# A change to a kernel

A Trainium2 kernel in raw Bass. Each change is traced through the code before it is run; then its result is given, and at the end why.

## The inputs

From the reference program:

~~~python
D_MODEL = 1024
BATCH = 1
SEQ = 512
DEPTH = 2
CHUNK = 64
RMS_EPS = 1e-6
SSM_GROUP = 16
SSM_WIDTH = D_MODEL // 4
SSM_GROUPS = SSM_WIDTH // SSM_GROUP
SSM_STATE = 64
GMLP_HEADS = 4
GMLP_HEAD_DIM = 64
GMLP_WIDTH = GMLP_HEADS * GMLP_HEAD_DIM
GMLP_BLOCK = 128
ATT_HEADS = 8
ATT_HEAD_DIM = 64
ATT_WIDTH = ATT_HEADS * ATT_HEAD_DIM
KV_RANK = 128
IDX_HEADS = 4
IDX_DIM = 64
TOPK_MAX = 256
Q_BLOCK = 128
MIX_WIDTH = SSM_WIDTH + GMLP_WIDTH + ATT_WIDTH
IN_SIZES = (SSM_WIDTH, GMLP_WIDTH, GMLP_WIDTH, ATT_WIDTH, KV_RANK, IDX_HEADS * IDX_DIM, IDX_DIM, IDX_HEADS)
IN_WIDTH = sum(IN_SIZES)
IN_SPLITS = [sum(IN_SIZES[:i + 1]) for i in range(len(IN_SIZES) - 1)]
PEER_HEADS = 8
PEER_KEY_DIM = 128
PEER_N_KEYS = 128
PEER_N_EXPERTS = PEER_N_KEYS * PEER_N_KEYS
PEER_TOPK = 16
PEER_TOKEN_BLOCK = 128
kernel_name = "hybrid_s5_gmlp_dsa_peer_adaln"
~~~

The reference program's inputs, by name, type and shape:

~~~text
x: float32 [1, 512, 1024]
c: float32 [1, 1024]
norm1_g: float32 [2, 1024]
norm2_g: float32 [2, 1024]
w_mod: float32 [2, 1024, 6144]
b_mod: float32 [2, 6144]
w_in: float32 [2, 1024, 1732]
ssm_a_re_log: float32 [2, 16, 64]
ssm_a_im: float32 [2, 16, 64]
ssm_b_re: float32 [2, 16, 64, 16]
ssm_b_im: float32 [2, 16, 64, 16]
ssm_c_re: float32 [2, 16, 16, 64]
ssm_c_im: float32 [2, 16, 16, 64]
ssm_d: float32 [2, 256]
ssm_log_dt: float32 [2, 16]
ssm_w_glu: float32 [2, 256, 256]
ssm_b_glu: float32 [2, 256]
gmlp_w_sp: float32 [2, 4, 128, 128]
gmlp_b_sp: float32 [2, 4, 128]
kv_norm_g: float32 [2, 128]
w_uk: float32 [2, 8, 64, 128]
w_uv: float32 [2, 8, 128, 64]
w_out: float32 [2, 1024, 1024]
peer_w_q: float32 [2, 1024, 1024]
peer_k1: float32 [2, 128, 64]
peer_k2: float32 [2, 128, 64]
peer_u: float32 [2, 16384, 1024]
peer_v: float32 [2, 16384, 1024]
final_g: float32 [1024]
~~~

## The kernel

This version passes the check below. Parts that the changes do not touch are left out, as marked.

~~~python
import math
from contextlib import ExitStack
import concourse.bass as bass
from concourse import mybir
F32 = mybir.dt.float32
I32 = mybir.dt.int32
U32 = mybir.dt.uint32
ALU = mybir.AluOpType
ACT = mybir.ActivationFunctionType
AXX = mybir.AxisListType.X
D = 1024
T = 128
SEQ = 512
NB = SEQ // T
DEPTH = 2
# ... lines 16 to 18 left out
AH, AHD, RANK = 8, 64, 128
IH = 4
TOPK = 128
# ... lines 22 to 29 stand in the diff
NEG = -1e30
GONE = -3e38
GELU_A, GELU_S = 0.044715, math.sqrt(2.0 / math.pi)
# ... lines 33 to 44 stand in the diff
    n = (DOTS_FIRST if is_first(b) else DOTS)[stage]
    return n if i is None else n[i]
# ... lines 47 to 57 stand in the diff
    with ctx:
        def sb(name, cols, dt=F32, rows=128):
# ... lines 60 to 66 stand in the diff
        wk = sb("wk", 4 * D)
# ... lines 68 to 86 stand in the diff
        sm = pr[:, 0:40 * 8]
# ... lines 88 to 91 left out
        py = ps("py", D)
        pj = [ps("pj0", 512), ps("pj1", 512)]
        pw = ps("pw", 4 * 512)
        x_mid = nc.dram_tensor("x_mid", [SEQ, D], F32, kind="Internal").ap()
        x_mix = nc.dram_tensor("x_mix", [SEQ, D], F32, kind="Internal").ap()
        ux = A["peer_u"].rearrange("l e d -> (l e) d")
        vx = A["peer_v"].rearrange("l e d -> (l e) d")
        def col(i, n=1):
            return cols[:, i:i + n]
        SS1, RS1, SS2, RS2, B128, LIMP, PCOL, HALF, ODD = range(9)
        V5, R5, MU, DEN, NM, RD, WSC, DSK, BGH, CACT, EVEN = 9, 14, 19, 23, 31, 39, 47, 51, 53, 55, 63
        S = {n: ctx.enter_context(nc.semaphore(n)) for n in NAMES}
        nums = sorted(s.num for s in S.values())
# ... lines 105 to 126 stand in the diff
                eng.dma_start(dst, src, allow_slow_non_contiguous=True).then_inc(S["params"], 16)
                npar[0] += 1
# ... lines 129 to 148 left out
            par(wuv[:, :].rearrange("p (h d) -> p h d", h=8), A["w_uv"][l].rearrange("h r d -> r h d"))
# ... lines 150 to 156 stand in the diff
        @block.gpsimd
        def _(pool):
# ... lines 159 to 167 left out
            pool.iota(wk[:, 512:528].bitcast(I32), pattern=[[1, 16]], base=0, channel_multiplier=0).then_inc(consts, 1)
# ... lines 169 to 216 stand in the diff
                        e = spread[0]
# ... lines 218 to 224 stand in the diff
                def copy(dst, src, sem):
                    a.activation(dst, src, ACT.Copy).then_inc(S[sem], 1)
                def modulation(n0, n1):
# ... lines 228 to 245 stand in the diff
                    for n in range(4):
# ... lines 247 to 258 stand in the diff
                                     scale=0.5, bias=col(BGH + j)).then_inc(S["z_th"], 1)
# ... lines 260 to 263 left out
                    for n in range(2):
                        a.wait_ge(S["qa_ps"], n + 1)
                        a.activation(hh[:, n * 512:(n + 1) * 512], pj[n][:, :], ACT.Copy,
                                     scale=AHD ** -0.5).then_inc(S["qa_sb"], 1)
# ... lines 268 to 301 left out
                    for n in range(2):
                        a.wait_ge(S["pq_ps"], n + 1)
                        copy(pr[:, n * 512:(n + 1) * 512], pj[n][:, :], "pq_sb")
                        if n == 0:
# ... lines 306 to 342 stand in the diff
                def turn(dst, src, last=None):
                    m = t.transpose(dst, src, ident[:, :])
                    if last:
                        m.then_inc(S[last], 1)
# ... lines 347 to 355 left out
                def modulation(n0, n1, crep):
                    for n in range(n0, n1):
                        wt = weights()
                        if n >= 2:
                            t.wait_ge(S["mod_sb"], n - 1)
                        for k in range(KT):
                            t.matmul(pj[n % 2][:, :], crep[:, k * 128:(k + 1) * 128], wt[:, k * 512:(k + 1) * 512],
# ... lines 363 to 370 stand in the diff
                        t.wait_ge(S["b_loaded"], 16)
                        modulation(0, MOD_EARLY - 1, mixT)
                        t.wait_ge(S["e_ready"], 1)
# ... lines 374 to 378 left out
                        for h in range(4):
                            turn(pw[:, 1024 + h * 128:1152 + h * 128], wk[:, 2048 + h * 128:2176 + h * 128])
# ... lines 381 to 386 stand in the diff
                             "hT_ps" if k % 4 == 3 else None)
                    t.wait_ge(S["hT_sb"], 2)
# ... lines 389 to 398 left out
                    wt = weights()
# ... lines 400 to 405 stand in the diff
                        mm = across(pj[1][:, 256 + f * 128:384 + f * 128], wt, 512, 256 + f * 128, 128)
                    mm.then_inc(S["proj_ps"], 1)
                    t.wait_ge(S["proj_sb"], 1)
                    for ri, BB in enumerate((BBre, BBim)):
                        for j in range(2):
                            for q in range(4):
                                mm = t.matmul(pw[:, q * 512 + ri * 256 + j * 128:q * 512 + ri * 256 + (j + 1) * 128],
# ... lines 413 to 423 stand in the diff
                    across(pj[1][:, 0:128], wt, gc, 0, 128)
# ... lines 425 to 430 stand in the diff
                        for q in range(4):
                            m = q * 2 + j
                            dst = pj[0][32 * q:32 * q + 32, j * 128:(j + 1) * 128]
                            cs = slice(j * 128 + 32 * q, j * 128 + 32 * q + 32)
# ... lines 435 to 441 stand in the diff
                        t.matmul(dst, wk[:, 1024 + h * 64:1088 + h * 64], wsT[:, h * 128:(h + 1) * 128], start=True, stop=False)
                        mm = t.matmul(dst, ones[0:1, 0:64], bsp[0:1, h * 128:(h + 1) * 128], start=False, stop=True)
                    mm.then_inc(S["g_ps"], 1)
# ... lines 445 to 450 stand in the diff
                            mm = t.matmul(pj[0][:, 256 + jo * 128:384 + jo * 128],
# ... lines 452 to 454 left out
                    t.wait_ge(S["bu_used"], 1)
                    for h in range(IH):
                        lo = 64 * (h % 2)
                        at = 1408 if h < 2 else 1536
# ... lines 459 to 514 left out
                        mm.then_inc(S["out_ps"], 1)
# ... lines 516 to 522 stand in the diff
                    for n in range(2):
# ... lines 524 to 526 left out
                        mm.then_inc(S["pq_ps"], 1)
                        mix(mix_by(b, "queries", n))
                    t.wait_ge(S["pq_sb"], 2)
                    for half in range(2):
                        for f in range(PH):
# ... lines 532 to 541 stand in the diff
        def _(v):
# ... lines 543 to 549 left out
            v.tensor_copy(col(ODD), it[:, 1:2]).then_inc(consts, 1)
# ... lines 551 to 557 stand in the diff
                    ins.then_inc(S["chain"], 1)
                    v.wait_ge(S["chain"], chained[0])
                def note(ins):
                    chained[0] += 1
                    ins.then_inc(S["chain"], 1)
# ... lines 563 to 588 stand in the diff
                    link(v.tensor_scalar(dst.bitcast(I32), bits, -1.0, float(0x5f3759df), ALU.mult, ALU.add))
# ... lines 590 to 731 left out
                    v.tensor_copy(m8[:, :], mag).then_inc(S["e_ready"], 1)
# ... lines 733 to 752 left out
                def gained(i, gain, count):
                    v.scalar_tensor_tensor(mod(i), mod(i), 1.0, gain, ALU.add, ALU.mult).then_inc(S["gained"], 1)
# ... lines 755 to 765 stand in the diff
                    else:
                        link(v.tensor_scalar(col(B128), col(B128), 128.0, None, ALU.add))
# ... lines 768 to 774 stand in the diff
                    bre, bim = pq[:, :, 0, :], pq[:, :, 1, :]
# ... lines 776 to 783 left out
                    v.tensor_tensor(q4(t4), bre, sinq, ALU.mult).then_inc(S["bu_used"], 1)
# ... lines 785 to 803 left out
                    v.tensor_tensor(state[:, 8:16], last(t2), last(t4), ALU.add).then_inc(S["prods"], 1)
# ... lines 805 to 834 left out
                    v.tensor_tensor(yt, yt, y, ALU.mult).then_inc(S["glu_in"], 1)
                    v.wait_ge(S["glu_th"], 1)
# ... lines 837 to 850 stand in the diff
                    note(v.tensor_scalar(am, nd0[:, :], col(LIMP), NEG, ALU.is_ge, ALU.mult))
# ... lines 852 to 859 left out
# ... lines 860 to 868 stand in the diff
                        v.wait_ge(S["mod_sb"], 10)
                        v.wait_ge(S["gain2_in"], 16)
# ... lines 871 to 876 left out
                    for h in range(AH):
# ... lines 878 to 884 left out
# ... lines 885 to 899 stand in the diff
# ... lines 900 to 904 left out
# ... lines 905 to 910 stand in the diff
                    settled()
# ... lines 912 to 917 stand in the diff
# ... lines 918 to 927 left out
                    for h in range(PH):
# ... lines 929 to 941 stand in the diff
                    e1, e2 = hT[:, 512:640], hT[:, 640:768]
# ... lines 943 to 952 left out
                    for src, half, dst in ((af, 0, e1), (bf, 1, e2)):
                        link(v.tensor_tensor(eq, src.unsqueeze(2).broadcast_to([128, 128, 16]),
                                             iota16[:, :].unsqueeze(1).broadcast_to([128, 128, 16]), ALU.is_equal))
# ... lines 956 to 981 stand in the diff
                        xn = wk[:, D:2 * D]
# ... lines 983 to 985 left out
                        rsqrt(col(RS1), col(SS1), it[:, 2:3])
# ... lines 987 to 996 stand in the diff
        def _(sp):
# ... lines 998 to 1004 stand in the diff
                    users = ([("mod_ps", i + 1) for i in range(MOD_EARLY)] + users
# ... lines 1006 to 1015 left out
                if mixers:
                    if is_first(b):
                        sp.dma_start(sm[:, 312:320], A["c"].rearrange("o (k p) -> p (o k)", p=128),
                                     allow_slow_non_contiguous=True).then_inc(S["c_loaded"], 16)
                        sp.dma_start(modb[0:1, :], A["b_mod"][l].rearrange("(o n) -> o n", o=1)).then_inc(S["b_loaded"], 16)
                    src = A["x"].rearrange("o s d -> (o s) d") if l == 0 else x_mid
                    sp.dma_start(xs[:, :], src[bass.ds(b * T, T), :]).then_inc(S["x_in"], 16)
                    if is_first(b):
                        for n in range(MOD_EARLY):
# ... lines 1025 to 1030 stand in the diff
                        sp.wait_ge(S["scored"], 1)
                        sp.dma_start(wk[:, 3 * D:4 * D], bcast(A["norm2_g"][l])).then_inc(S["gain2_in"], 16)
# ... lines 1033 to 1035 left out
                    sp.wait_ge(S["x1_ready"], 2)
# ... lines 1037 to 1044 stand in the diff
                    if gl == DEPTH - 1:
# ... lines 1046 to 1053 stand in the diff
                        sp.wait_ge(S[f"w_l{i}"], 16 * ((wn[0] - (0 if is_first(b) else 2)) // 2))
                sp.wait_ge(arrive, 4)
                sp.sem_inc(arrive, -4)
                sp.sem_clear(range(nums[0], nums[-1] + 1))
# ... lines 1058 to 1063 stand in the diff
        "peer_v", "final_g"]
def kernel(**inputs):
# ... lines 1066 to 1069 left out
    arrays, A = {}, {}
# ... lines 1071 to 1073 left out
        A[name] = nc.dram_tensor(f"in_{name}", a.shape, mybir.dt.from_np(a.dtype), kind="ExternalInput").ap()
# ... lines 1075 to 1078 left out
~~~

## The check

Each version is built for the chip and then run in the instruction-level simulator with its race detector on. The run must end, and the outputs must be finite and agree with the reference within bounds. A version can fail by a data race, a semaphore race, a deadlock, NaN or inf, wrong values, a read of memory that it has not written, or a refusal by the build. The simulator fills memory that was never written with NaN and refuses most reads of bytes that still belong to an earlier tile. The race detector takes semaphore waits and drains, with what follows from them, as order. Queue order serves between TensorE's matmuls and transposes, except in the row-tile case below; on another engine it does not order a compute instruction's write after an earlier compute instruction's read, whatever the distance. It also counts as data races, when nothing orders them, two engines on one PSUM bank and 32-partition quadrant, reads included; two matmuls from different row tiles of one tiling mode into one bank and quadrant; and two Pool instructions in which different Q7 cores both read or both write the same 16 partitions, the cores being counted from each operand's start partition. A wait on an engine's compute instruction covers its earlier compute instructions. Most reads of SBUF or PSUM bytes last written under another tensor's name are refused, padding included.

## Change 1, to the kernel above

~~~diff
--- before.py
+++ after.py
@@ -22,8 +22,8 @@
 PH, PK, NKEY = 8, 16, 128
 HK = PH * PK
 NEXP = NKEY * NKEY
-NR = 16
-NTOK = T // 4
+NR = 8
+NSTEP = T // 4
 NWM = 4
 WML = 31 + 33 * 16
 MOD_EARLY = 9
@@ -33,12 +33,17 @@
 C_V, C_Q, C_CKV, C_QI, C_KI, C_WI = 512, 768, 1280, 1408, 1664, 1728
 GROUPS = [(0, 512), (512, 512), (1024, 512), (1536, IN_W - 1536)]
 SHIFT1, SCALE1, GATE1, SHIFT2, SCALE2, GATE2 = range(6)
-DOTS = {"start": 10, "projected": [0, 36, 62, 84], "states": 104, "gated": HK}
-DOTS_FIRST = {"prepared": [8, 18, 28, 38, 48, 56, 64, 72, 80, 88], "start": 92, "projected": [0, 100, 108, 114],
-              "states": 120, "gated": HK}
-MIX = {"picked": 7, "heads": [8, 8, 9, 10, 11, 11, 12, 13], "values": 14, "x1": 17, "h2": 18, "queries": [20, 22],
-       "routing": 26}
-MIX_FIRST = dict(MIX, mod=[0, 0, 0, 0, 0, 0, 0, 0, 0, 2, 4, 6])
+DOTS = {"start": 5, "projected": [0, 14, 18, 21], "states": 30, "gated": 34, "scored": 38,
+        "picked": [38 + (r + 1) * 10 // 16 for r in range(16)], "heads": [48 + (h + 1) * 26 // 8 for h in range(8)],
+        "values": 82, "x1": 83, "queries": 95, "routing": [101, 107, 113, 117, 120, 122, 124]}
+DOTS_FIRST = {"prepared": [4, 8, 12, 15, 18, 21, 24, 27, 30, 33], "start": 36, "projected": [0, 43, 46, 49],
+              "states": 56, "gated": 59, "scored": 62, "picked": [62 + (r + 1) // 2 for r in range(16)],
+              "heads": [70 + (h + 1) * 18 // 8 for h in range(8)], "values": 94, "x1": 95, "queries": 104,
+              "routing": [108, 112, 115, 118, 120, 122, 124]}
+MIX = {"start": 1, "projected": [2, 3, 4, 5], "states": 6, "gated": 7, "picked": 11,
+       "heads": [11, 12, 13, 13, 14, 15, 16, 17], "values": 18, "x1": 19, "h2": 20, "queries": [21, 22], "routing": 27}
+MIX_FIRST = dict(MIX, mod=[1, 2, 2, 3, 4, 5, 6, 7, 8, 14, 15, 16], start=9, projected=[9, 10, 11, 12], states=13, gated=13,
+                 picked=17, heads=[17, 18, 18, 19, 20, 20, 21, 22], values=23, x1=24, h2=25, queries=[26, 27], routing=29)
 def is_first(b):
     return isinstance(b, int) and b == 0
 def dots_by(b, stage, i=None):
@@ -47,11 +52,11 @@
 def mix_by(b, stage, i=None):
     n = (MIX_FIRST if is_first(b) else MIX)[stage]
     return n if i is None else n[i]
-NAMES = """x_in ss1 h_ready hT_ps hT_sb proj_ps proj_sb ki_cached bu_ps bu_used prods y_ps glu_in glu_th
+NAMES = """x_in idx_moved bsp_in ss1 h_ready hT_ps hT_sb proj_ps proj_sb ki_cached bu_ps bu_used prods y_ps glu_in glu_th
 yg_ready z_ps z_th vn_ready ckvn_ready g_ps mix_ready ckvT_ps ckv_cached sc_ps relu_sb qa_ps qa_sb
 lg_ps lg_used nmax exp_done p_ready pt_ps pt_sb o_ps o_sb yc_ps yc_sb out_ps x1_ready ss2 h2_ready
-h2T_ps h2T_sb pq_ps pq_sb s_ps top_ready gexp routed chain act_pre act_th w_ready wT_ps wT_sb wm_ready eT_ps dots
-mixed xn_ready x_stored x1_loaded x1_saved cc_exp crep_ready e_ready e_ps mod_ps mod_sb gained b_loaded params scored gain2_in c_loaded w_l0 w_l1
+h2T_ps h2T_sb pq_ps pq_sb s_ps top_ready gexp routed chain act_pre act_th w_ready wT_ps wT_sb wm_ready dots
+mixed xn_ready x1_loaded x1_saved cc_exp crep_ready e_ready e_ps mod_ps mod_sb gained b_loaded params scored gain2_in c_loaded w_l0 w_l1
 gain_in state_re""".split()
 def build(nc, A, out):
     ctx = ExitStack()
@@ -60,7 +65,8 @@
             return ctx.enter_context(nc.sbuf_tensor(name, [rows, cols], dt))
         def ps(name, cols):
             return ctx.enter_context(nc.psum_tensor(name, [128, cols], F32))
-        ring = [sb(f"ring{i}", D) for i in range(NR)]
+        ringU = [sb(f"ringU{i}", D) for i in range(NR)]
+        ringV = [sb(f"ringV{i}", D) for i in range(NR)]
         wm = [sb(f"wm{i}", WML) for i in range(2)]
         wring = [sb(f"wring{i}", KT * 512) for i in range(2)]
         modb = sb("modb", 6 * D)
@@ -68,19 +74,21 @@
         xs, hh, hT = sb("xs", D), sb("hh", D), sb("hT", D)
         mixT = sb("mixT", D)
         pr = sb("pr", 3 * 512 + 260)
-        h2, g2g = sb("h2", D), sb("g2g", D)
+        h2g, g2g = sb("h2g", D), sb("g2g", D)
         cosT, sinT = sb("cosT", D), sb("sinT", D)
         BBre, BBim = sb("BBre", 256), sb("BBim", 256)
         CCre, nCre, nCim = sb("CCre", 256), sb("nCre", 256), sb("nCim", 256)
         wglu, wuk, wuv, wsT = sb("wglu", 512), sb("wuk", 512), sb("wuv", 512), sb("wsT", 512)
-        kT, kvg, bsp = sb("kT", 128), sb("kvg", 128), sb("bsp", 512, rows=1)
+        kT, kvg = sb("kT", 128), sb("kvg", 128)
+        bsp = mixT[0:1, 512:1024]
         ckv_all, ckvT_all, kiT_all = sb("ckv_all", 512), sb("ckvT_all", 512), sb("kiT_all", 512)
         nd0 = sb("nd0", 512, mybir.dt.float16)
         ident = sb("ident", 128)
         ones = sb("ones", 128, rows=1)
-        gate = sb("gate", HK)
-        idx, idxT = sb("idx", HK, U32), sb("idxT", T, U32)
-        acts, wts = sb("acts", HK), sb("wts", HK)
+        gate_w, gate_g = sb("gate_w", HK), sb("gate_g", HK)
+        idx_w, idx_g = sb("idx_w", HK, U32), sb("idx_g", HK, U32)
+        idxT, idxTn = sb("idxT", T, U32), sb("idxTn", T, U32)
+        acts, wts, wT = sb("acts", HK), sb("wts", HK), sb("wT", T)
         val, vix = pr[:, 1024:1280], pr[:, 1280:1536].bitcast(U32)
         cv, cpos = pr[:, 1536:1664], pr[:, 1664:1792].bitcast(U32)
         m8, top8 = sb("m8", 8), sb("top8", 8)
@@ -105,22 +113,27 @@
         assert nums == list(range(nums[0], nums[0] + len(nums)))
         arrive = ctx.enter_context(nc.semaphore("arrive"))
         go = {e: ctx.enter_context(nc.semaphore("go_" + e)) for e in ("pool", "act", "pe", "dve")}
-        land = [ctx.enter_context(nc.semaphore(f"land{i}")) for i in range(NR)]
+        landU = [ctx.enter_context(nc.semaphore(f"landU{i}")) for i in range(NR)]
+        landV = [ctx.enter_context(nc.semaphore(f"landV{i}")) for i in range(NR)]
         consts = ctx.enter_context(nc.semaphore("consts"))
-        LAND = 16 * (HK + T) // NR
-        NPAR = 33
+        x_stored = ctx.enter_context(nc.semaphore("x_stored"))
+        LANDU, LANDV = 16 * HK // NR, 16 * T // NR
+        NPAR = 32
         def meet(eng, name):
             eng.drain().then_inc(arrive, 1)
             eng.wait_ge(go[name], 1)
             eng.sem_inc(go[name], -1)
         def legs(eng, leg):
-            leg(0, 0, True, None, 0)
-            with eng.Fori(1, NB) as b:
-                leg(0, b, True, (0, b - 1), (b - 1) * LAND)
-            leg(1, 0, True, (0, NB - 1), (NB - 1) * LAND)
-            with eng.Fori(1, NB) as b:
-                leg(1, b, True, (1, b - 1), (b + (NB - 1)) * LAND)
-            leg(1, 0, False, (1, NB - 1), (2 * NB - 1) * LAND)
+            leg(0, 0, True, None, None)
+            leg(0, 1, True, 0, None)
+            with eng.Fori(2, NB) as b:
+                leg(0, b, True, (b - 1) * LANDU, (0, b - 2, (b - 2) * LANDV))
+            leg(1, 0, True, 3 * LANDU, (0, 2, 2 * LANDV))
+            leg(1, 1, True, 4 * LANDU, (0, 3, 3 * LANDV))
+            with eng.Fori(2, NB) as b:
+                leg(1, b, True, (b + 3) * LANDU, (1, b - 2, (b + 2) * LANDV))
+            leg(1, None, False, 7 * LANDU, (1, 2, 6 * LANDV))
+            leg(1, None, False, None, (1, 3, 7 * LANDV))
         def parameter_loads(eng, l):
             npar = [0]
             def par(dst, src):
@@ -150,7 +163,6 @@
             par(cols[:, DSK:DSK + 2], A["ssm_d"][l].rearrange("(j p) -> p j", p=128))
             par(cols[:, BGH:BGH + 2], A["ssm_b_glu"][l].rearrange("(j p) -> p j", p=128))
             par(kvg[:, :], A["kv_norm_g"][l].partition_broadcast(128))
-            par(bsp[0:1, :], A["gmlp_b_sp"][l].rearrange("(o h) t -> o (h t)", o=1))
             par(hh[:, :], A["norm1_g"][l].partition_broadcast(128))
             assert npar[0] == NPAR, npar
         block = ctx.enter_context(nc.Block())
@@ -169,48 +181,54 @@
             pool.wait_ge(consts, 10)
             pool.affine_select(out=ident[:, :], in_=ident[:, :], compare_op=ALU.not_equal, fill=1.0,
                                base=0, pattern=[[-1, 128]], channel_multiplier=1).then_inc(consts, 1)
-            def leg(l, b, mixers, g, before):
-                def fetch(r):
-                    if r < HK:
-                        src, at = ux, idx[:, r:r + 1]
-                    else:
-                        m, j = divmod(r - HK, 4)
-                        src, at = vx, idxT[:, 32 * j + m:32 * j + m + 1]
+            def leg(l, b, mixers, u, v_):
+                def fetch_u(k, idx):
                     pool.indirect_dma_start(
-                        out=ring[r % NR][:, :], out_offset=None, in_=src,
-                        in_offset=bass.IndirectOffsetOnAxis(ap=at, axis=0),
-                    ).then_inc(land[r % NR], 16)
-                if g is not None:
-                    for r in range(NR, HK + T):
-                        if r - NR < HK:
-                            pool.wait_ge(S["dots"], r - NR + 1)
-                        else:
-                            pool.wait_ge(S["mixed"], r - NR - HK + 1)
-                        fetch(r)
+                        out=ringU[k % NR][:, :], out_offset=None, in_=ux,
+                        in_offset=bass.IndirectOffsetOnAxis(ap=idx[:, k:k + 1], axis=0),
+                    ).then_inc(landU[k % NR], 16)
+                def fetch_v(r, idx):
+                    m, j = divmod(r, 4)
+                    pool.indirect_dma_start(
+                        out=ringV[r % NR][:, :], out_offset=None, in_=vx,
+                        in_offset=bass.IndirectOffsetOnAxis(ap=idx[:, 32 * j + m:32 * j + m + 1], axis=0),
+                    ).then_inc(landV[r % NR], 16)
+                for r in range(NR, T):
+                    if u is not None:
+                        pool.wait_ge(S["dots"], r - NR + 1)
+                        fetch_u(r, idx_g)
+                    if v_ is not None:
+                        if r == NR:
+                            pool.wait_ge(S["idx_moved"], 1 if u is None else 2)
+                        pool.wait_ge(S["mixed"], r - NR + 1)
+                        fetch_v(r, idxT)
+                if u is not None:
+                    if v_ is None:
+                        pool.wait_ge(S["idx_moved"], 1)
+                    for r in range(NR):
+                        if v_ is not None:
+                            pool.wait_ge(S["mixed"], T - NR + r + 1)
+                        fetch_v(r, idxTn)
+                    pool.wait_ge(S["dots"], HK)
+                elif v_ is not None:
+                    pool.wait_ge(S["mixed"], T)
                 if mixers:
                     pool.wait_ge(S["routed"], 1)
-                    for r in range(NR):
-                        if g is not None:
-                            pool.wait_ge(S["mixed"], T - NR + r + 1)
-                        fetch(r)
-                meet(pool, "pool")
+                pool.sem_inc(arrive, 1)
+                if mixers:
+                    for k in range(NR):
+                        fetch_u(k, idx_w)
+                pool.wait_ge(go["pool"], 1)
+                pool.sem_inc(go["pool"], -1)
             legs(pool, leg)
         @block.scalar
         def _(a):
             a.wait_ge(consts, 18)
-            def leg(l, b, mixers, g, before):
+            def leg(l, b, mixers, u, v_):
                 spread, mixed = [0], [0]
-                def tanh_w():
-                    a.wait_ge(S["act_pre"], 1)
-                    a.activation(wts[:, :], wts[:, :], ACT.Tanh, scale=GELU_S).then_inc(S["act_th"], 1)
                 def columns(n):
-                    if g is None:
+                    if v_ is None:
                         return
-                    if spread[0] == 0:
-                        tanh_w()
-                        a.wait_ge(S["wT_ps"], 1)
-                        a.activation(acts[:, :], py[:, 0:128], ACT.Copy).then_inc(S["wT_sb"], 1)
-                        a.wait_ge(S["wT_sb"], 1)
                     most = min(T // 16, mixed[0] // NWM + 2)
                     assert -(-n // NWM) <= most, (n, mixed[0])
                     while spread[0] < most:
@@ -218,7 +236,7 @@
                         if e >= 2:
                             a.wait_ge(S["mixed"], 16 * (e - 1))
                         a.activation(wm[e % 2][:, 31:WML].rearrange("p (j i s) -> p j i s", j=4, s=33)[:, :, :, 0],
-                                     acts[:, :].rearrange("p (j m) -> p j m", j=4)[:, :, NWM * e:NWM * (e + 1)],
+                                     wT[:, :].rearrange("p (j m) -> p j m", j=4)[:, :, NWM * e:NWM * (e + 1)],
                                      ACT.Copy).then_inc(S["wm_ready"], 1)
                         spread[0] += 1
                     mixed[0] = n
@@ -228,18 +246,20 @@
                     for n in range(n0, n1):
                         a.wait_ge(S["mod_ps"], n + 1)
                         copy(modb[:, n * 512:(n + 1) * 512], pj[n % 2][:, :], "mod_sb")
-                        if n >= MOD_EARLY:
-                            columns(mix_by(b, "mod", n))
+                        columns(mix_by(b, "mod", n))
                 if mixers:
                     if is_first(b):
                         a.wait_ge(S["c_loaded"], 16)
                         a.activation(cols[:, EVEN - 8:EVEN], sm[:, 312:320], ACT.Exp, scale=-1.0).then_inc(S["cc_exp"], 1)
                     if is_first(b):
+                        if l > 0:
+                            a.wait_ge(S["x_in"], 16)
                         parameter_loads(a, l)
                         modulation(0, MOD_EARLY)
                         a.wait_ge(S["gained"], 1)
                     a.wait_ge(S["x_in"], 16)
                     a.activation(hh[:, :], xs[:, :], ACT.Square, accum_out=col(SS1)).then_inc(S["ss1"], 1)
+                    columns(mix_by(b, "start"))
                     for n in range(2):
                         a.wait_ge(S["hT_ps"], n + 1)
                         copy(hT[:, n * 512:(n + 1) * 512], pj[n][:, :], "hT_sb")
@@ -247,12 +267,16 @@
                         a.wait_ge(S["proj_ps"], n + 1)
                         wide = 512 if n < 3 else 260
                         copy(pr[:, n * 512:n * 512 + wide], pj[n % 2][:, 0:wide], "proj_sb")
+                        if n < 3:
+                            columns(mix_by(b, "projected", n))
                     copy(kiT_all[:, bass.ds(b * T, T)], pj[1][:, 128:256], "ki_cached")
+                    columns(mix_by(b, "states"))
                     a.wait_ge(S["ckvT_ps"], 1)
                     copy(ckvT_all[:, bass.ds(b * T, T)], pj[1][:, 256:384], "ckv_cached")
                     copy(ckv_all[:, bass.ds(b * T, T)], wk[:, 1664:1792], "ckv_cached")
                     a.wait_ge(S["glu_in"], 1)
                     a.activation(wk[:, 256:512], wk[:, 256:512], ACT.Tanh, scale=GELU_S).then_inc(S["glu_th"], 1)
+                    columns(mix_by(b, "gated"))
                     a.wait_ge(S["z_ps"], 1)
                     for j in range(2):
                         a.activation(wk[:, 512 + j * 128:640 + j * 128], pj[0][:, 256 + j * 128:384 + j * 128], ACT.Tanh,
@@ -306,37 +330,38 @@
                             columns(mix_by(b, "queries", 1))
                     columns(mix_by(b, "routing"))
                     a.wait_ge(S["top_ready"], 1)
-                    a.activation(gate[:, :], gate[:, :], ACT.Exp).then_inc(S["gexp"], 1)
-                while mixed[0] < T // 4:
-                    if g is None:
-                        break
-                    columns(min(T // 4, mixed[0] + NWM))
+                    a.activation(gate_w[:, :], gate_w[:, :], ACT.Exp).then_inc(S["gexp"], 1)
+                if v_ is not None:
+                    while mixed[0] < NSTEP:
+                        columns(min(NSTEP, mixed[0] + NWM))
+                if u is not None:
+                    a.wait_ge(S["act_pre"], 1)
+                    a.activation(wts[:, :], wts[:, :], ACT.Tanh, scale=GELU_S).then_inc(S["act_th"], 1)
+                    a.wait_ge(S["wT_ps"], 1)
+                    a.activation(wT[:, :], pj[1][:, 0:128], ACT.Copy).then_inc(S["wT_sb"], 1)
                 meet(a, "act")
             legs(a, leg)
         @block.tensor
         def _(t):
             t.wait_ge(consts, 11)
-            def leg(l, b, mixers, g, before):
+            def leg(l, b, mixers, u, v_):
                 done = [0]
                 def mix(n):
-                    if g is None:
+                    if v_ is None:
                         return
-                    if done[0] == 0:
-                        t.wait_ge(S["w_ready"], 1)
-                        turn(py[:, 0:128], wts[:, :], "wT_ps")
                     while done[0] < n:
                         m = done[0]
                         e, i = divmod(m, NWM)
                         t.wait_ge(S["wm_ready"], e + 1)
                         for j in range(4):
-                            r = HK + 4 * m + j
-                            t.wait_ge(land[r % NR], before + 16 * (r // NR + 1))
+                            r = 4 * m + j
+                            t.wait_ge(landV[r % NR], v_[2] + 16 * (r // NR + 1))
                         for c in range(2):
                             for j in range(4):
                                 at = 31 + 33 * (NWM * j + i) - m
                                 mm = t.matmul(py[32 * j:32 * j + 32, c * 512:(c + 1) * 512], wm[e % 2][:, at:at + 32],
-                                              ring[(HK + 4 * m + j) % NR][:, c * 512:(c + 1) * 512],
-                                              start=m == 0, stop=m == T // 4 - 1)
+                                              ringV[(4 * m + j) % NR][:, c * 512:(c + 1) * 512],
+                                              start=m == 0, stop=m == NSTEP - 1)
                                 if c == 1:
                                     mm.then_inc(S["mixed"], 1)
                         done[0] += 1
@@ -363,8 +388,9 @@
                                      start=k == 0, stop=False)
                         t.matmul(pj[n % 2][:, :], ones[0:1, :], modb[0:1, n * 512:(n + 1) * 512],
                                  start=False, stop=True).then_inc(S["mod_ps"], 1)
-                        if n >= MOD_EARLY:
-                            mix(mix_by(b, "mod", n))
+                        mix(mix_by(b, "mod", n))
+                if u is not None:
+                    t.wait_ge(S["idx_moved"], 1 if v_ is None else 2)
                 if mixers:
                     if is_first(b):
                         t.wait_ge(S["crep_ready"], 1)
@@ -381,6 +407,7 @@
                         turn(pw[:, 1536:1664], wk[:, 1792:1920], "e_ps")
                         modulation(MOD_EARLY - 1, MOD_EARLY, mixT)
                         t.wait_ge(S["mod_sb"], MOD_EARLY)
+                    mix(mix_by(b, "start"))
                     t.wait_ge(S["h_ready"], 1)
                     for k in range(KT):
                         turn(pj[k // 4][:, (k % 4) * 128:(k % 4 + 1) * 128], hh[:, k * 128:(k + 1) * 128],
@@ -400,6 +427,7 @@
                     for f in range(4):
                         mm = across(pj[0][:, f * 128:(f + 1) * 128], wt, 512, f * 128, 128)
                     mm.then_inc(S["proj_ps"], 1)
+                    mix(mix_by(b, "projected", 0))
                     wt = weights()
                     along(pj[1][:, 0:256], wt, 512, 0, 256)
                     for f in range(2):
@@ -413,11 +441,13 @@
                                               BB[32 * q:32 * q + 32, j * 128:(j + 1) * 128],
                                               pr[32 * q:32 * q + 32, j * 128:(j + 1) * 128], start=True, stop=True)
                     mm.then_inc(S["bu_ps"], 1)
+                    mix(mix_by(b, "projected", 1))
                     wt = weights()
                     for f in range(2):
                         across(pj[0][:, f * 128:(f + 1) * 128], wt, 512, f * 128, 128)
                     along(pj[0][:, 256:384], wt, 512, 256, 128)
                     across(pj[0][:, 384:512], wt, 512, 384, 128).then_inc(S["proj_ps"], 1)
+                    mix(mix_by(b, "projected", 2))
                     wt = weights()
                     gc = GROUPS[3][1]
                     t.wait_ge(S["proj_sb"], 2)
@@ -425,6 +455,7 @@
                     across(pj[1][0:64, 128:256], wt, gc, 128, 64)
                     across(pj[1][64:128, 128:256], wt, gc, 128, 64)
                     along(pj[1][:, 256:260], wt, gc, 192, 4).then_inc(S["proj_ps"], 1)
+                    mix(mix_by(b, "projected", 3))
                     t.wait_ge(S["prods"], 1)
                     t.wait_ge(S["proj_sb"], 3)
                     for j in range(2):
@@ -435,7 +466,9 @@
                             for i, (C, at) in enumerate(((CCre, 0), (nCre, 2048), (nCim, 1024), (nCim, 3072))):
                                 mm = t.matmul(dst, C[:, cs], wk[:, at + m * 128:at + (m + 1) * 128], start=i == 0, stop=i == 3)
                     mm.then_inc(S["y_ps"], 1)
+                    mix(mix_by(b, "states"))
                     t.wait_ge(S["vn_ready"], 1)
+                    t.wait_ge(S["bsp_in"], 16)
                     t.wait_ge(S["ki_cached"], 1)
                     for h in range(4):
                         dst = pj[1][64 * (h % 2):64 * (h % 2) + 64, (h // 2) * 128:(h // 2 + 1) * 128]
@@ -445,6 +478,7 @@
                     t.wait_ge(S["ckvn_ready"], 1)
                     t.wait_ge(S["mix_ready"], 1)
                     turn(pj[1][:, 256:384], wk[:, 1664:1792], "ckvT_ps")
+                    mix(mix_by(b, "gated"))
                     t.wait_ge(S["yg_ready"], 1)
                     for jo in range(2):
                         for ji in range(2):
@@ -516,7 +550,7 @@
                     mix(mix_by(b, "x1"))
                     t.wait_ge(S["h2_ready"], 1)
                     for k in range(KT):
-                        turn(pj[k // 4][:, (k % 4) * 128:(k % 4 + 1) * 128], h2[:, k * 128:(k + 1) * 128],
+                        turn(pj[k // 4][:, (k % 4) * 128:(k % 4 + 1) * 128], hh[:, k * 128:(k + 1) * 128],
                              "h2T_ps" if k % 4 == 3 else None)
                     mix(mix_by(b, "h2"))
                     t.wait_ge(S["h2T_sb"], 2)
@@ -532,10 +566,14 @@
                             mm = t.matmul(pw[:, (half * 8 + f) * 128:(half * 8 + f + 1) * 128], pr[64 * half:64 * half + 64, f * 128:(f + 1) * 128],
                                           kT[64 * half:64 * half + 64, :], start=True, stop=True)
                     mm.then_inc(S["s_ps"], 1)
-                mix(T // 4)
+                    mix(mix_by(b, "routing"))
+                mix(NSTEP)
                 if mixers:
                     t.wait_ge(S["routed"], 1)
-                    turn(pj[0][:, 0:128], hT[:, 512:640], "eT_ps")
+                    turn(pj[0][:, 0:128], hT[:, 512:640])
+                if u is not None:
+                    t.wait_ge(S["w_ready"], 1)
+                    turn(pj[1][:, 0:128], wts[:, :], "wT_ps")
                 meet(t, "pe")
             legs(t, leg)
         @block.vector
@@ -551,7 +589,7 @@
             v.wait_ge(consts, 17)
             v.tensor_scalar(col(EVEN), col(ODD), -1.0, 1.0, ALU.mult, ALU.add).then_inc(consts, 1)
             v.wait_ge(consts, 18)
-            def leg(l, b, mixers, g, before):
+            def leg(l, b, mixers, u, v_):
                 done, chained = [0], [0]
                 def link(ins):
                     chained[0] += 1
@@ -563,26 +601,24 @@
                 def settled():
                     v.wait_ge(S["chain"], chained[0])
                 def gathered(n):
-                    if g is None:
+                    if u is None:
                         return
                     while done[0] < n:
                         k = done[0]
-                        v.wait_ge(land[k % NR], before + 16 * (k // NR + 1))
-                        v.tensor_tensor_reduce(out=ring[k % NR][:, :], in0=ring[k % NR][:, :], in1=h2[:, :],
+                        v.wait_ge(landU[k % NR], u + 16 * (k // NR + 1))
+                        v.tensor_tensor_reduce(out=ringU[k % NR][:, :], in0=ringU[k % NR][:, :], in1=h2g[:, :],
                                                scale=1.0, scalar=0.0, op0=ALU.mult, op1=ALU.add,
                                                accum_out=acts[:, k:k + 1]).then_inc(S["dots"], 1)
                         done[0] += 1
                 def activate():
-                    if g is not None:
-                        v.wait_ge(S["dots"], HK)
-                        link(v.tensor_tensor(wts[:, :], acts[:, :], acts[:, :], ALU.mult))
-                        link(v.tensor_scalar(wts[:, :], wts[:, :], GELU_A, 1.0, ALU.mult, ALU.add))
-                        v.tensor_tensor(wts[:, :], wts[:, :], acts[:, :], ALU.mult).then_inc(S["act_pre"], 1)
+                    v.wait_ge(S["dots"], HK)
+                    link(v.tensor_tensor(wts[:, :], acts[:, :], acts[:, :], ALU.mult))
+                    link(v.tensor_scalar(wts[:, :], wts[:, :], GELU_A, 1.0, ALU.mult, ALU.add))
+                    v.tensor_tensor(wts[:, :], wts[:, :], acts[:, :], ALU.mult).then_inc(S["act_pre"], 1)
                 def weigh():
-                    if g is not None:
-                        v.wait_ge(S["act_th"], 1)
-                        link(v.scalar_tensor_tensor(wts[:, :], wts[:, :], 1.0, acts[:, :], ALU.add, ALU.mult))
-                        v.tensor_tensor(wts[:, :], wts[:, :], gate[:, :], ALU.mult).then_inc(S["w_ready"], 1)
+                    v.wait_ge(S["act_th"], 1)
+                    link(v.scalar_tensor_tensor(wts[:, :], wts[:, :], 1.0, acts[:, :], ALU.add, ALU.mult))
+                    v.tensor_tensor(wts[:, :], wts[:, :], gate_g[:, :], ALU.mult).then_inc(S["w_ready"], 1)
                 def rsqrt(dst, src, bits):
                     tmp = bits.bitcast(F32)
                     link(v.tensor_scalar(bits, src.bitcast(I32), 1, None, ALU.logical_shift_right))
@@ -755,11 +791,11 @@
                     v.wait_ge(S["gained"], count)
                 def mod(i, c0=0, n=D):
                     return modb[:, i * D + c0:i * D + c0 + n]
-                def normed(dst, ss, rs, scale, shift, ready):
+                def normed(ss, rs, scale, shift, ready):
                     link(v.tensor_scalar(col(ss), col(ss), 1.0 / D, EPS, ALU.mult, ALU.add))
                     rsqrt(col(rs), col(ss), it[:, 2:3])
-                    link(v.scalar_tensor_tensor(dst, xs[:, :], col(rs), mod(scale), ALU.mult, ALU.mult))
-                    v.tensor_tensor(dst, dst, mod(shift), ALU.add).then_inc(S[ready], 1)
+                    link(v.scalar_tensor_tensor(hh[:, :], xs[:, :], col(rs), mod(scale), ALU.mult, ALU.mult))
+                    v.tensor_tensor(hh[:, :], hh[:, :], mod(shift), ALU.add).then_inc(S[ready], 1)
                 def mixer():
                     if is_first(b):
                         parameters()
@@ -768,7 +804,7 @@
                         link(v.tensor_scalar(col(LIMP), col(LIMP), 128.0, None, ALU.add))
                     gathered(dots_by(b, "start"))
                     v.wait_ge(S["ss1"], 1)
-                    normed(hh[:, :], SS1, RS1, SCALE1, SHIFT1, "h_ready")
+                    normed(SS1, RS1, SCALE1, SHIFT1, "h_ready")
                     gathered(dots_by(b, "projected", 1))
                     v.wait_ge(S["bu_ps"], 1)
                     pq = pw[:, :].rearrange("p (q r x) -> p q r x", q=4, r=2)
@@ -837,14 +873,12 @@
                     link(v.scalar_tensor_tensor(y, yt, 1.0, y, ALU.add, ALU.mult))
                     v.tensor_scalar(y, y, 0.5, None, ALU.mult).then_inc(S["yg_ready"], 1)
                     gathered(dots_by(b, "gated"))
-                    activate()
                     v.wait_ge(S["z_th"], 2)
                     link(v.scalar_tensor_tensor(yt, wk[:, 512:768], 1.0, y, ALU.add, ALU.mult))
                     v.tensor_scalar(mixT[:, 0:256], yt, 0.5, None, ALU.mult).then_inc(S["mix_ready"], 1)
                     if is_first(b):
                         v.wait_ge(S["proj_ps"], 4)
                         v.tensor_copy(hT[:, :].rearrange("p (k m) -> p k m", k=KT), spread_c()).then_inc(S["crep_ready"], 1)
-                    weigh()
                     v.wait_ge(S["ckv_cached"], 2)
                     sc, am, nd, D_ = wk[:, 0:512], wk[:, 1024:1536], wk[:, 1536:2048], wk[:, 512:1024]
                     note(v.tensor_scalar(col(WSC, 4), pr[:, 1792:1796], 1.0 / 16, None, ALU.mult))
@@ -860,9 +894,11 @@
                     v.tensor_tensor(sc, sc, am, ALU.add).then_inc(S["scored"], 1)
                     v.wait_ge(S["scored"], 1)
                     link(v.tensor_tensor(nd, am, nd, ALU.add))
+                    gathered(dots_by(b, "scored"))
                     for r in range(TOPK // 8):
                         link(v.max(top8[:, :], sc))
                         link(v.match_replace(sc, top8[:, :], sc, GONE))
+                        gathered(dots_by(b, "picked", r))
                     link(v.tensor_scalar(D_, sc, -2e38, NEG, ALU.is_gt, ALU.mult))
                     link(v.tensor_tensor(D_, D_, nd, ALU.add))
                     if is_first(b):
@@ -885,15 +921,19 @@
                         v.tensor_reduce(col(NM + h), L, AXX, ALU.max, negate=True).then_inc(S["nmax"], 1)
                         if h >= 1:
                             scale_p(h - 1)
+                        gathered(dots_by(b, "heads", h))
                     scale_p(AH - 1)
+                    gathered(dots_by(b, "values"))
                     for n in range(2):
                         v.wait_ge(S["out_ps"], n + 1)
                         ns = slice(n * 512, (n + 1) * 512)
                         link(v.tensor_tensor(wk[:, ns], pj[n][:, :], mod(GATE1, n * 512, 512), ALU.mult))
                         v.tensor_tensor(xs[:, ns], xs[:, ns], wk[:, ns], ALU.add).then_inc(S["x1_ready"], 1)
                     v.wait_ge(S["x1_ready"], 2)
+                    gathered(dots_by(b, "x1"))
                     v.wait_ge(S["ss2"], 1)
-                    normed(h2[:, :], SS2, RS2, SCALE2, SHIFT2, "h2_ready")
+                    normed(SS2, RS2, SCALE2, SHIFT2, "h2_ready")
+                    gathered(dots_by(b, "queries"))
                     v.wait_ge(S["s_ps"], 1)
                     s16 = pw[:, :].rearrange("p (f n) -> p f n", f=16)
                     r16 = wk[:, 2048:4096].rearrange("p (f n) -> p f n", f=16)
@@ -905,6 +945,8 @@
                     for f in range(16):
                         note(v.max_index(i16[:, f, 0:8], v16[:, f, 0:8], s16[:, f, :]))
                         note(v.match_replace(r16[:, f, :], v16[:, f, 0:8], s16[:, f, :], GONE))
+                        if f % 8 == 7:
+                            gathered(dots_by(b, "routing", f // 8))
                     settled()
                     for f in range(16):
                         note(v.max(v16[:, f, 8:16], r16[:, f, :]))
@@ -912,6 +954,7 @@
                     for f in range(16):
                         note(v.max_index(i16[:, f, 8:16], v16[:, f, 8:16], r16[:, f, :]))
                     settled()
+                    gathered(dots_by(b, "routing", 2))
                     cand = wk[:, 0:2048].rearrange("p (h a b) -> p h a b", h=8, a=16)
                     va = val[:, 0:128].unsqueeze(2).broadcast_to([128, 128, 16]).rearrange("p (h a) b -> p h a b", h=8)
                     vb2 = val[:, 128:256].rearrange("p (h b) -> p h b", h=8).unsqueeze(2).broadcast_to([128, 8, 16, 16])
@@ -929,13 +972,15 @@
                         note(v.max_index(cp8[:, h, 0:8], cv8[:, h, 0:8], c8[:, h, :]))
                         note(v.match_replace(d8[:, h, :], cv8[:, h, 0:8], c8[:, h, :], GONE))
                     settled()
+                    gathered(dots_by(b, "routing", 3))
                     for h in range(PH):
                         note(v.max(cv8[:, h, 8:16], d8[:, h, :]))
                     settled()
                     for h in range(PH):
                         note(v.max_index(cp8[:, h, 8:16], cv8[:, h, 8:16], d8[:, h, :]))
                     settled()
-                    gw8 = gate[:, :].rearrange("p (h k) -> p h k", h=8)
+                    gathered(dots_by(b, "routing", 4))
+                    gw8 = gate_w[:, :].rearrange("p (h k) -> p h k", h=8)
                     v.tensor_tensor(gw8, cv8, cv8[:, :, 0:1].broadcast_to([128, 8, 16]), ALU.subtract).then_inc(S["top_ready"], 1)
                     pa, pb = hT[:, 768:896].bitcast(I32), hT[:, 896:1024].bitcast(I32)
                     af, bf, ixf = hT[:, 0:128], hT[:, 128:256], hT[:, 256:512]
@@ -956,26 +1001,31 @@
                         keys = ixf[:, half * 128:(half + 1) * 128].rearrange("p (h a) -> p h a", h=8)
                         link(v.tensor_tensor(eq4, eq4, keys.unsqueeze(2).broadcast_to([128, 8, 16, 16]), ALU.mult))
                         link(v.tensor_reduce(dst, eq, AXX, ALU.add))
+                        gathered(dots_by(b, "routing", 5 + half))
                     link(v.tensor_scalar(e1, e1, float(NKEY), float(l * NEXP), ALU.mult, ALU.add))
                     link(v.tensor_tensor(e1, e1, e2, ALU.add))
-                    link(v.tensor_copy(idx[:, :], e1))
+                    link(v.tensor_copy(idx_w[:, :], e1))
                     v.wait_ge(S["gexp"], 1)
                     link(v.tensor_reduce(cols[:, V5:V5 + 8], gw8, AXX, ALU.add))
                     link(v.reciprocal(cols[:, V5:V5 + 8], cols[:, V5:V5 + 8]))
                     link(v.tensor_scalar(cols[:, V5:V5 + 8], cols[:, V5:V5 + 8], 0.5, None, ALU.mult))
                     v.tensor_tensor(gw8, gw8, cols[:, V5:V5 + 8].unsqueeze(2).broadcast_to([128, 8, 16]), ALU.mult).then_inc(S["routed"], 1)
                     v.wait_ge(S["routed"], 1)
+                if v_ is not None:
+                    v.tensor_copy(idxT[:, :], idxTn[:, :]).then_inc(S["idx_moved"], 1)
+                    v.wait_ge(S["idx_moved"], 1)
+                if u is not None:
+                    v.tensor_copy(idxTn[:, :], pj[0][:, 0:128]).then_inc(S["idx_moved"], 1)
                 if mixers:
                     mixer()
-                if g is not None:
-                    if not mixers:
-                        gathered(HK)
-                        activate()
-                        weigh()
+                if u is not None:
+                    gathered(HK)
+                    activate()
+                if v_ is not None:
                     v.wait_ge(S["mixed"], T)
                     v.wait_ge(S["x1_loaded"], 16)
                     link(v.tensor_tensor(wk[:, 0:D], py[:, :], g2g[:, :], ALU.mult))
-                    if g[0] < DEPTH - 1:
+                    if v_[0] < DEPTH - 1:
                         v.tensor_tensor(wk[:, D:2 * D], wk[:, 0:D], wk[:, 3 * D:4 * D], ALU.add).then_inc(S["xn_ready"], 1)
                     else:
                         link(v.tensor_tensor(wk[:, D:2 * D], wk[:, 0:D], wk[:, 3 * D:4 * D], ALU.add))
@@ -987,10 +1037,15 @@
                         v.wait_ge(S["gain_in"], 16)
                         v.scalar_tensor_tensor(wk[:, D:2 * D], xn, col(RS1), wk[:, 2 * D:3 * D], ALU.mult,
                                                ALU.mult).then_inc(S["xn_ready"], 1)
+                if u is not None:
+                    weigh()
+                    v.wait_ge(S["w_ready"], 1)
                 if mixers:
-                    note(v.tensor_copy(g2g[:, :], mod(GATE2)))
-                    v.wait_ge(S["eT_ps"], 1)
-                    note(v.tensor_copy(idxT[:, :], pj[0][:, 0:128]))
+                    note(v.tensor_copy(h2g[:, :], hh[:, :]))
+                    note(v.tensor_copy(gate_g[:, :], gate_w[:, :]))
+                    note(v.tensor_copy(idx_g[:, :], idx_w[:, :]))
+                    if isinstance(b, int) and b == 1:
+                        note(v.tensor_copy(g2g[:, :], mod(GATE2)))
                 meet(v, "dve")
             legs(v, leg)
         @block.sync
@@ -998,7 +1053,12 @@
             sp.wait_ge(consts, 18)
             def bcast(row, n=128):
                 return row.partition_broadcast(n)
-            def leg(l, b, mixers, g, before):
+            def stored():
+                sp.wait_ge(x_stored, 16)
+                sp.sem_inc(x_stored, -16)
+            def leg(l, b, mixers, u, v_):
+                if v_ is not None:
+                    stored()
                 wn = [0 if is_first(b) else 2]
                 users = [("proj_ps", i + 1) for i in range(4)]
                 if is_first(b):
@@ -1025,6 +1085,8 @@
                             weights(A["w_mod"][l], n * 512, 512)
                     for c0, width in GROUPS if is_first(b) else GROUPS[2:]:
                         weights(A["w_in"][l], c0, width)
+                        if c0 == GROUPS[2][0]:
+                            sp.dma_start(bsp[0:1, :], A["gmlp_b_sp"][l].rearrange("(o h) t -> o (h t)", o=1)).then_inc(S["bsp_in"], 16)
                     if is_first(b):
                         for n in range(MOD_EARLY, 12):
                             weights(A["w_mod"][l], n * 512, 512)
@@ -1037,8 +1099,8 @@
                     sp.dma_start(x_mix[bass.ds(b * T, T), :], xs[:, :]).then_inc(S["x1_saved"], 16)
                     for c0, width in GROUPS[:2]:
                         weights(A["w_in"][l], c0, width)
-                if g is not None:
-                    gl, gb = g
+                if v_ is not None:
+                    gl, gb, _ = v_
                     if mixers:
                         sp.wait_ge(S["routed"], 1)
                     sp.dma_start(wk[:, 3 * D:4 * D], x_mix[bass.ds(gb * T, T), :]).then_inc(S["x1_loaded"], 16)
@@ -1046,8 +1108,9 @@
                         sp.dma_start(wk[:, 2 * D:3 * D], bcast(A["final_g"])).then_inc(S["gain_in"], 16)
                     sp.wait_ge(S["xn_ready"], 1)
                     dst = (out.rearrange("o s d -> (o s) d") if gl == DEPTH - 1 else x_mid)[bass.ds(gb * T, T), :]
-                    sp.dma_start(dst, wk[:, D:2 * D]).then_inc(S["x_stored"], 16)
-                    sp.wait_ge(S["x_stored"], 16)
+                    sp.dma_start(dst, wk[:, D:2 * D]).then_inc(x_stored, 16)
+                elif u is not None:
+                    sp.sem_inc(x_stored, 16)
                 if mixers:
                     sp.wait_ge(S["x1_saved"], 16)
                     for i in range(2):
@@ -1058,6 +1121,7 @@
                 for s in go.values():
                     sp.sem_inc(s, 1)
             legs(sp, leg)
+            stored()
 _INS = ["x", "c", "norm1_g", "norm2_g", "w_mod", "b_mod", "w_in", "ssm_a_re_log", "ssm_a_im", "ssm_b_re",
         "ssm_b_im", "ssm_c_re", "ssm_c_im", "ssm_d", "ssm_log_dt", "ssm_w_glu", "ssm_b_glu", "gmlp_w_sp",
         "gmlp_b_sp", "kv_norm_g", "w_uk", "w_uv", "w_out", "peer_w_q", "peer_k1", "peer_k2", "peer_u",
~~~

### Trace

1. The hunks in order.
 - Constants: NR 8; DOTS and MIX tables rewritten.
 - NAMES: idx_moved and bsp_in added; eT_ps and x_stored taken out.
 - SBUF: ring split into ringU and ringV, h2 becomes h2g, bsp aliases mixT row 0, and gate, idx and idxT are doubled; wT is added.
 - Semaphores: landU, landV, and x_stored outside the cleared range; NPAR 32. `legs` is now three deep.
 - Pool: two interleaved fetch streams, with arrival by a plain `sem_inc`.
 - Scalar and Tensor: mixing is spread over the whole leg, and wT moves to the leg's end through pj[1].
 - Vector: dots spread, idxTn copied out of pj[0] at leg start, four copies at leg end.
 - Sync: `stored()` and the bsp load.

2. Space. Rings stay at 16 × 4096 B. bsp gives back 2048 B; gate, idx, idxTn and wT add 4 × 512 B. Net growth is 0.

3. Leg counts. LANDU = 16·128/8 = 256 = LANDV. Leg (0,1) has u = 0; leg (0,2) has u = 256 and v_ count 0; leg (1,0) has 768 and 512; the last leg has v_ 7·256. The wait `v_[2] + 16 * (r // NR + 1)` ends at +256. Each block therefore gets dots one leg later and mixing two legs later, and the bases agree.

4. x_stored. Leg (0,1) gives 16 by `sp.sem_inc(x_stored, 16)`. Leg (0,2) takes it in `stored()` and its DMA gives 16 again. The final `stored()` takes the last. The store reads wk[D:2D] into the next leg, but x_in and c_loaded are issued after `stored()`, and parameter loads with l > 0 wait for x_in. x_mid block 3 is stored in leg (1,1) and loaded in (1,3): in time.

5. bsp in mixT. Do the first leg's early modulation matmuls still read mixT when it loads? The bsp DMA follows the weight load of group 2, number 11 in that leg. The users list holds nine mod_ps entries and then proj_ps, so a two-slot ring puts that load behind proj_ps 1, after every matmul reading mixT as crep. The body of `weights` is left out. PE waits bsp_in before reading it.

6. Can the coupled pool loop deadlock? At trip r, `fetch_u(r)` waits dots r−7 and `fetch_v(r)` waits mixed r−7. So `gathered(n)` needs mixed ≥ n−9, and `mix(m)` needs dots ≥ 4m−8. For a middle leg:
 - projected 14 needs 5: step 2 (8).
 - 21 needs 12: step 3.
 - states 30 needs 21: step 6 (24), the states entry.
 - gated 34 needs 25: step 7 (28).
 - scored 38 needs 29: step 8, inside picked (11).
 - picked 48 needs 39: step 10.

7. Gated looks dangerous: `gathered(dots_by(b, "gated"))` stands before the printed mix_ready increment, while PE waits mix_ready 1 before step 7. In the passing code PE waits mix_ready 1 before z_ps, and Vector waits z_th before that printed increment; with only that one increment it would hang. So an earlier increment exists among the left-out lines, and step 7 does not depend on gathered(34).

8. Heads: 51, 54, 57, 61, 64, 67, 70, 74 need steps 11, 12, 12, 13, 14, 15, 16, 17; the table gives 11, 12, 13, 13, 14, 15, 16, 17. PE's place inside the head loop is left out. Values 82 needs 73, one more than step 18 gives (72), but PE can go on through out_ps to `mix(x1)` = 19 before it waits h2_ready, and that gives 76. Queries 95 needs 86: step 22. At routing, gathered(101) needs step 23, and mix(27) needs dots 100: they interleave. PE's last step needs dots 120, below routing's 124.

9. First leg: start 36 needs 27; PE has done step 7 (28) before it waits e_ready. Scored 62 needs 53: step 14, mod[9]. Heads ends at 88, needing 79: step 20 of 22. Values 94 needs 85: 22 of 23. The column assertion holds: from 8 to 9, ceil(9/4) = 3 against 4.

10. wT. Scalar rewrites wT after reading it for wm on its own queue. Its wait on wT_ps comes from a PE transpose that follows `mix(NSTEP)`, which waited wm_ready 8. The earlier reads are thus ordered. pj[1] is free by then, since PE waited pq_sb 2.

11. pj[0] across the leg. PE writes it after routed and drains; Vector reads it next leg before `idx_moved`, and PE waits 2 (1 when v_ is None) before touching pj. No bank conflict. DVE converts index values below 32768 exactly.

12. Leg-end copies. h2g, idx_g and gate_g are overwritten after dots 128 and w_ready are waited. g2g is read under `link`, then rewritten only at b == 1, after blocks 2 and 3 of the earlier layer: leg (1,1) still reads layer 0's gate before the copy.

13. idx_w: the prefetch after `arrive` reads it. Vector rewrites it at routing, after `gathered` has waited landU for slots 0 to 7.

14. idxTn: `fetch_v(r, idxTn)` for r 0 to 7 is issued late in a leg, and Vector writes idxTn at the next leg's start with no landV wait. Is the index read ordered? The Trainium skill's DMA page says that for a Pool-issued DMA the Q7 cores compute the descriptors, so the index is consumed by the Pool instruction. That instruction precedes `pool.sem_inc(arrive, 1)`, SP waits arrive 4, and go releases Vector; by the check's rule a wait on an engine's compute instruction covers its earlier compute instructions. If the read were charged to the transfer instead, nothing would order it. The printed lines favour the first reading but do not prove it.

15. Clears: Pool's waits all precede its arrival, and land and x_stored lie outside the cleared names. No increment appears unordered.

16. The schedule tables fit their bounds at the checked points, counts and buffers agree, and no certain fault appears. The riskiest access is the idxTn overwrite, closed by the arrive and go handshake if index reads belong to the Pool instruction; a data race there is the main alternative. The forecast is a pass with moderate confidence.

Verdict before the run: it passes the check (chance of passing: 60 in 100).

### Result

The version failed with a data race.

~~~text
RaceCondition: Single-core race (core 0)
WRITE(idxTn) without proper synchronization with prior op READ(idxTn) that updates landV0 to 16, but this WRITE only waited on landV0 >= 0.
Prior Instruction I-577 :  PL DMACopy out=[dt.float32@ringV0_set:[[1024, 128], [1, 1024]]] in=[dt.float32@in_peer_v_set:[[1024, 32768], [1, 1024]], dt.uint32@idxTn_set:[[128, 128], [1, 1]], R[Pool_last_index_575]] queue=qPoolDynamic mode=Copy oob_is_err=True cce_op=AluOpType.bypass single_packet=False ant_dge_precooked=False  update:S[landV0]+=16
Current Instruction I-14407 : DVE TensorCopy wait:S[idx_moved]>=1 out=[dt.uint32@idxTn_set:[[128, 128], [1, 128]]] in=[dt.float32@pj0_set:[[512, 128], [1, 128]]]  update:S[idx_moved]++1
~~~

## Trying a fix

Step 14 named this overwrite and its second reading holds: the index read of I-577, `fetch_v(0, idxTn)`, lasts until its transfer raises landV0 to 16. I-14407 waited only for 0, so Vector itself must wait for all eight slots.

~~~diff
--- before.py
+++ after.py
@@ -1016,4 +1016,7 @@
                     v.wait_ge(S["idx_moved"], 1)
                 if u is not None:
+                    if v_ is not None:
+                        for i in range(NR):
+                            v.wait_ge(landV[i], v_[2] + 16)
                     v.tensor_copy(idxTn[:, :], pj[0][:, 0:128]).then_inc(S["idx_moved"], 1)
                 if mixers:
~~~

The eight prefetches are already issued, so `v_[2] + 16` arrives without Vector's help. The next increment of each slot follows Pool's wait for idx_moved 2, hence these waits, so no semaphore race arises. Printed reads of idxT, idx_g and idx_w are covered by mixed or landU waits. No space changes. Later legs, their tight schedule tables and the values remain unproven. Chance of passing: 77 in 100.

The patched version passed the check.

The run confirms that waits on `landV` before the copy clear the reported race, with no other failure; the patched version was not run on a chip. This cures the fault, and gives up the overlap of these prefetches with Vector's work from that copy on. "Vector itself must wait" is too strong: Pool could wait for the same counts before `pool.sem_inc(arrive, 1)`.

## Why change 1 failed

The deciding rule comes from the message: the race detector holds an indirect DMA's index read open until that DMA's own completion increment, which `arrive` and `go` do not carry.

On a chip the outcome is unclear: the PSUM page says a sequencer instruction waits only for dispatch of earlier ones.

Before the change, idxT was rewritten after `v.wait_ge(S["mixed"], T)`, which followed PE's waits on `land`.

The trace in hindsight. Step 14 found the right buffer, writer and readers, and noted "with no landV wait", then leaned the wrong way. Its false step, under the check, is "so the index is consumed by the Pool instruction": who computes the descriptors does not settle when the index read ends. It also assumed that "a wait on an engine's compute instruction covers its earlier compute instructions" stretches from `pool.sem_inc(arrive, 1)` to the index reads of the earlier `indirect_dma_start` calls. In the printed code those DMAs announce completion only by `.then_inc(landV[r % NR], 16)`, and the change replaced `meet(pool, "pool")`, which drained, with a bare `sem_inc`; no run shows whether a drain there would have covered the transfers.

Step 16 carried the error on by calling the access closed if index reads belong to the Pool instruction, though it named a data race there as the main alternative. Step 13 shows the contrast: idx_w is safe because Vector waits landU of slots 0 to 7 before rewriting it. The stage counts in steps 6 to 9 recount correctly.

To carry over. When a tile that holds the indices of indirect DMAs is written again, check that the new write is ordered after those DMAs' own completion semaphores, directly or through another engine's wait; under the check, a `sem_inc` later on the issuing queue, with neither a wait that covers those semaphores nor an explicit drain before it, does not order the index reads.
